# A change to a kernel

A Trainium2 kernel in raw Bass. Each change is traced through the code before it is run; then its result is given, and at the end why.

## The inputs

From the reference program:

~~~python
D_MODEL = 1024
BATCH = 1
SEQ = 256
DEPTH = 1
D_MIX = D_MODEL
ATTN_WIDTH = D_MIX // 2
N_DIFF_HEADS = 4
DIFF_HEAD_DIM = ATTN_WIDTH // (2 * N_DIFF_HEADS)
DIFF_V_DIM = 2 * DIFF_HEAD_DIM
ATTN_QK = N_DIFF_HEADS * 2 * DIFF_HEAD_DIM
POOL_WIDTH = D_MIX - ATTN_WIDTH
POOL_WINDOWS = (2, 4, 8, 16)
N_POOL_GROUPS = len(POOL_WINDOWS)
POOL_GROUP_DIM = POOL_WIDTH // N_POOL_GROUPS
D_IN_PROJ = 2 * ATTN_QK + ATTN_WIDTH + POOL_WIDTH
ROPE_THETA = 500000.0
ROPE_DIM = DIFF_HEAD_DIM // 4
Q_BLOCK = 128
N_EXPERTS = 32
TOP_K = 4
D_EXPERT = D_MODEL
SWIGLU_LIMIT = 7.0
SWIGLU_ALPHA = 1.702
MOE_BLOCK = 128
PLE_DIM = 256
EPS = 1e-6
N_Q_HEADS = 8
N_KV_HEADS = 2
GROUP = N_Q_HEADS // N_KV_HEADS
HEAD_DIM = 64
ROT_DIM = HEAD_DIM // 4
WINDOW = 128
ATTN_BLOCK = 128
ATTN_WIDTH_2 = N_Q_HEADS * HEAD_DIM
KV_WIDTH = N_KV_HEADS * HEAD_DIM
HGRN_HEADS = 4
HGRN_KEY_DIM = 128
HGRN_VAL_DIM = 128
HGRN_KEY_WIDTH = HGRN_HEADS * HGRN_KEY_DIM
HGRN_WIDTH = HGRN_HEADS * HGRN_VAL_DIM
def setup_inputs(seed=0):
    out = dict(first_inputs(seed))
    for name, value in second_inputs(seed + 1).items():
        if name != "x":
            out[name + "_2"] = value
    return out
def setup_inputs(seed=0):
    import zlib
    import numpy as np
    out = dict(_drawn_inputs(seed))
    spreads = {}
    factors = {'lam_k2': 5.372,
     'b_gate': 3.732,
     'b_up': 8.0,
     'b_down': 6.212,
     'ple_gate_norm': 6.747,
     'ple_post_norm': 5.24,
     'norm1_w_2': 4.134,
     'q_norm_w_2': 8.0,
     'k_norm_w_2': 7.299,
     'attn_sinks_2': 200.0,
     'hgrn_lower_bounds_2': 2.836,
     'hgrn_norm_w_2': 20.326,
     'b_router_group_2': 64.0,
     'b_router_expert_2': 64.0,
     'norm2_w_2': 8.0,
     'w_router_group_2': 3.638,
     'w_router_expert_2': 3.527,
     'w_gate_experts_2': 3.305,
     'w_up_experts_2': 3.115,
     'w_down_experts_2': 3.111}
    for name, (base, spread) in spreads.items():
        noise = np.random.default_rng([zlib.crc32(name.encode()), seed]).standard_normal(out[name].shape)
        drawn = base * np.exp(spread * noise) if base else spread * noise
        out[name] = __import__('jax').numpy.asarray(drawn.astype(out[name].dtype))
    for name, factor in factors.items():
        out[name] = (out[name] * factor).astype(out[name].dtype)
    return out
~~~

## The kernel

This version passes the check below. Parts that the changes do not touch are left out, as marked.

~~~python
import math
from contextlib import ExitStack
import numpy as np
import concourse.bass as bass
from concourse import mybir
from concourse.bass import ds
F32 = mybir.dt.float32
I32 = mybir.dt.int32
ALU = mybir.AluOpType
ACT = mybir.ActivationFunctionType
X = mybir.AxisListType.X
P = 128
T = 256
TT = T // P
D = 1024
DC = D // P
# ... lines 17 to 24 stand in the diff
ROPE_THETA = 500000.0
ROT = 16
SUB = 16
NSUB = T // SUB
LAMBDA_INIT = 0.8 - 0.6 * math.exp(-0.3 * 0)
A_NORM, F_NORM, G_NORM, N1_NORM, N2_NORM = range(5)
NORM_NTH = (1, 4, 5, 7, 10)
QK_NTH, SUB_NTH, EMB_NTH, QK2_NTH, HG_NTH = 2, 3, 6, 8, 9
def two_blocks(nc, w, out):
    ctx = ExitStack()
    sems = {}
    def sem(name):
        if name not in sems:
            sems[name] = ctx.enter_context(nc.semaphore(name))
        return sems[name]
    def sb(name, shape, dt=F32):
        return ctx.enter_context(nc.sbuf_tensor(name, shape, dt))
    with ctx:
        ring = sb("ring", [P, SLOTS, SLOT])
        h = sb("h", [P, TT, D])
        xs = sb("xs", [P, TT, D])
        xT = sb("xT", [P, DC, T])
        Z = sb("Z", [P, TT, 4864])
        scr = sb("scr", [P, 9216])
        ps = ctx.enter_context(nc.psum_tensor("ps", [P, 8, 512], F32))
        ident = sb("ident", [P, P])
        zeros = sb("zeros", [P, P])
        ones = sb("ones", [P, P])
        mask_own = sb("mask_own", [P, 2 * P])
        mask_win = sb("mask_win", [P, 2 * P])
        tri = sb("tri", [P, P])
        blk = sb("blk", [P, P])
        spread = sb("spread", [P, P + SUB - 1])
        iota = sb("iota", [P, CAP])
# ... lines 59 to 65 stand in the diff
        posf = sb("posf", [P, 2 * TT])
        ang = sb("ang", [P, 4, 8])
        red = sb("red", [P, 2, 4, 8])
        trig = sb("trig", [P, 2, 4, 8])
        qkw = sb("qkw", [P, 2, 64])
        qkw2 = sb("qkw2", [P, 2, 64])
        lams = sb("lams", [P, 4, 64])
        subln = sb("subln", [P, P])
        brt = sb("brt", [P, E])
        brt2 = sb("brt2", [P, 36])
        sinks = sb("sinks", [P, 8])
        lbc = sb("lbc", [P, 2, 4])
        lb = sb("lb", [P, 3, 4])
        hnorm = sb("hnorm", [P, P])
        st = sb("st", [P, 160])
        lst = sb("lst", [1, 48], I32)
        def bank(k):
            return ps[:, k, :]
# ... lines 84 to 86 left out
        qkT = scr[:, 0:2048].rearrange("p (g t) -> p g t", t=T)
        sc1 = scr[:, 2048:4096].rearrange("p (g k) -> p g k", k=T)
        sc0 = scr[:, 4096:5120].rearrange("p (g k) -> p g k", k=P)
        tmp = scr[:, 5120:6144]
        wT = scr[:, 6144:7680].rearrange("p (g q) -> p g q", q=P)
        poolT = scr[:, 7680:8704].rearrange("p (g t) -> p g t", t=T)
        poolM = Z[:, 0, 2048:4096].rearrange("p (s g t) -> p s g t", s=2, g=4)
        wpool = Z[:, 1, 2048:2560].rearrange("p (g d) -> p g d", g=4)
        pscale = Z[:, 1, 2560:3072]
        post = Z[:, 1, 3840:4864]
        bias_gu = Z[:, 0, 0:512]
        bias_dn = Z[0:E, 0, 2048:3072]
        act_g, act_t, act_h = (Z[:, 0, 3072 + 512 * k:3584 + 512 * k] for k in range(3))
        moe = Z[:, 1, :]
# ... lines 101 to 118 stand in the diff
        front = [cols("w_in", 512 * k, 512) for k in range(4)] + [cols("w_out", 512 * k, 512) for k in range(2)]
        def slot(s, c, n):
            return ring[:, s, 0:c * n].rearrange("p (c n) -> p c n", c=c)
        W2 = "w_in_2"
        middle = [(cols("w_ple_proj", 0, 1024), 4), (cols("w_ple_gate", 0, 512), 6), (cols("w_ple_gate", 512, 512), 8),
                  (cols(W2, 0, 512), 10), (cols(W2, 512, 256), 12), (cols(W2, 768, 512), 14),
# ... lines 125 to 132 left out
        HC = (4, 2)
        GATES = ("w_gate", "w_gate_experts_2")
        UPS = ("w_up", "w_up_experts_2")
        DOWNS = ("w_down", "w_down_experts_2")
# ... lines 137 to 139 left out
        def expert_loads(k, e, s0):
            def src(name, text, **sizes):
                return w[name][0, ds(e, 1)].rearrange(text, p=P, **sizes)
            if k == 0:
                loads = []
                for i, name in enumerate((GATES[0], UPS[0])):
                    for q in range(2):
                        v = src(name, "a (p c) n -> p (a c n)")
                        loads.append((s0 + 2 * i + q, ring[:, s0 + 2 * i + q, :], v[:, SLOT * q:SLOT * (q + 1)]))
                v = src(DOWNS[0], "a (j p c) n -> p j (a c n)", j=2)
                for j in range(2):
                    loads.append((s0 + 4 + j, ring[:, s0 + 4 + j, :], v[:, j, :]))
                return loads
            loads = []
            for q in range(2):
# ... lines 155 to 162 stand in the diff
        PAIR = (1, 2)
        NEXT = (["one_hot", "one_hot", "bias", "picked"], ["one_hot", "one_hot", "picked"])
        OWN = (["gated", "gated", "gate_min", "clip", "prod", "hidden", "hid"], ["gated", "gated", "prod", "hidden"])
        AHEAD = ("one_hot", "picked", "rows", "gathered", "turned")
        STEPS = {"act": ["rows", "sigmoid", "back", "hid", "y"], "pe": ["gathered", "turned", "back", "hid", "scattered"]}
        def count(k, q, who, step, p):
            if q[0] == "m":
                before = 0 if k == 0 else E + 1 if step in AHEAD else E
                return (2 if step in ("one_hot", "gated") else 1) * (p + 1 + before)
# ... lines 172 to 174 left out
        def done_by(q, who, step):
            return sem(f"m_{who}_{step}" if q[0] == "m" else q + who)
        def after(eng, k, q, who, step, p):
            eng.wait_ge(done_by(q, who, step), count(k, q, who, step, p))
# ... lines 179 to 205 left out
        def _(sp):
            for a in range(TT):
                sp.dma_start(h[:, a, :], w["x"][0, a * P:(a + 1) * P, :]).then_inc(sem("x_loaded"), 16)
            for k, name in enumerate(("attn_norm", "ffn_norm", "ple_gate_norm", "norm1_w_2", "norm2_w_2")):
                sp.dma_start(gcol[:, k, :], w[name][0].rearrange("(p c) -> p c", p=P)).then_inc(sem("gains_loaded"), 16)
            for s, (src, c, n) in enumerate(front):
                sp.dma_start(slot(s, c, n), src).then_inc(full[s], 16)
            def experts(k, first):
                for u in range(PAIR[k]):
                    for s, dst, src in expert_loads(k, u, PER[k] * u):
                        first(s)
                        sp.dma_start(dst, src).then_inc(full[s], 16)
                with sp.Fori(1, E // PAIR[k]) as n:
                    for u in range(PAIR[k]):
                        for s, dst, src in expert_loads(k, n * PAIR[k] + u, PER[k] * u):
                            sp.wait_ge(free[s], n + FREE0[k][s])
                            sp.dma_start(dst, src).then_inc(full[s], 16)
                sp.wait_ge(sem("list"), k + 1)
                n = sp.value_load(lst[0:1, 0:1], min_val=0, max_val=NLIST)
                with sp.If(n > 0):
                    with sp.Fori(0, n) as i:
                        e = sp.value_load(lst[0:1, ds(i + 1, 1)], min_val=0, max_val=E - 1)
                        seen = [0] * SLOTS
                        for s, dst, src in expert_loads(k, e, 0):
# ... lines 230 to 233 left out
                            sp.dma_start(dst, src).then_inc(sem(f"over_full{k}_{s}"), 16)
# ... lines 235 to 237 left out
            for i, ((src, c, n), _) in enumerate(middle):
# ... lines 239 to 243 left out
                sp.dma_start(slot(s, c, n), src).then_inc(full[s], 16)
            last_use = [max(x[1] for x in middle[s::SLOTS]) for s in range(SLOTS)]
            experts(1, lambda s: sp.wait_ge(sem("dense2"), last_use[s]))
            for a in range(TT):
                sp.wait_ge(sem("moe_out"), TT + a + 1)
# ... lines 249 to 251 left out
        def _(pool):
            done = [0]
            def step(ins):
                ins.then_inc(sem("pool_chain"), 1)
                done[0] += 1
                pool.wait_ge(sem("pool_chain"), done[0])
# ... lines 258 to 261 left out
            pool.affine_select(out=ident[:, :], in_=ident[:, :], compare_op=ALU.not_equal, fill=1.0, base=0,
                               pattern=[[-1, P]], channel_multiplier=1).then_inc(sem("ident"), 1)
            for k in range(ROT // 2):
                pool.memset(freq[:, k:k + 1], float(np.float32(ROPE_THETA) ** np.float32(-2 * k / ROT)))
# ... lines 266 to 273 left out
            select(mask_win[:, 0:P], ALU.is_gt, NEG, 0, [[1, P]], -1)
            select(tri[:, :], ALU.is_gt, 0.0, 0, [[1, P]], -1)
            select(blk[:, :], ALU.is_ge, 0.0, 0, [[-SUB, P // SUB], [0, SUB]], 1)
            select(blk[:, :], ALU.is_ge, 0.0, SUB - 1, [[SUB, P // SUB], [0, SUB]], -1)
            step(pool.iota(iota[:, :], pattern=[[1, CAP]], base=0, channel_multiplier=0,
# ... lines 279 to 286 stand in the diff
                for t in range(win - 1):
                    last = pool.memset(poolM[:, 0, g, t:t + 1], 1.0 / (t + 1))
                step(last)
                select(band, ALU.is_ge, 0.0, 0, [[-P, 2], [1, T]], -1)
                select(band, ALU.is_ge, 0.0, win - 1, [[P, 2], [-1, T]], 1)
            for s in range(2):
                v = poolM[:, s, :, s * P:(s + 1) * P]
                step(pool.tensor_tensor(v, v, ident[:, None, :].broadcast_to([P, 4, P]), ALU.subtract))
            pool.wait_ge(sem("ident"), 1)
            step(pool.tensor_tensor(sel[:, 0:E], ident[:, 0:E], ident[:, E:2 * E], ALU.add))
            for r in (2, 3):
                step(pool.tensor_tensor(sel[:, 0:E], sel[:, 0:E], ident[:, r * E:(r + 1) * E], ALU.add))
# ... lines 299 to 304 left out
            for dst, src in ((wrt[:, :, 0:E], w["w_router"][0].rearrange("(p c) e -> p c e", p=P)),
# ... lines 306 to 310 left out
                pool.dma_start(dst, src).then_inc(sem("router_loaded"), 16)
# ... lines 312 to 317 left out
            for dst, src in ((wrt[:, :, 0:4], w["w_router_group_2"][0].rearrange("(p c) e -> p c e", p=P)),
                             (wrt[:, :, 4:36], w["w_router_expert_2"][0].rearrange("(p c) e -> p c e", p=P))):
                pool.dma_start(dst, src).then_inc(sem("router_loaded"), 16)
        @block.scalar
        def _(act):
            def load(dst, src, name="small_loaded"):
                act.dma_start(dst, src, allow_slow_non_contiguous=src.shape[-1] * src.ap[-1][0] != src.shape[-1]).then_inc(sem(name), 16)
# ... lines 325 to 356 left out
            for j in range(8):
                act.wait_ge(sem("proj"), j + 1)
                act.copy(Z[:, j % 2, (j // 2) * 512:(j // 2 + 1) * 512], bank((4 + j) % 8)).then_inc(sem("z_copied"), 1)
# ... lines 360 to 363 left out
            for g in range(2):
                act.copy(poolT[:, 2 * g:2 * g + 2, :], bank(4 + g).rearrange("p (g t) -> p g t", g=2)).then_inc(sem("pool_copied"), 1)
# ... lines 366 to 380 left out
            act.copy(wT[:, 4:8, :], bank(5).rearrange("p (g q) -> p g q", g=4)).then_inc(sem("w_copied_act"), 1)
# ... lines 382 to 387 left out
            def experts(k, ready):
                norm((F_NORM, N2_NORM)[k], ready)
                if k == 1:
                    act.wait_ge(sem("group_max"), 1)
                    for a in range(TT):
                        act.activation(few[:, 100 + 4 * a:104 + 4 * a], logit[:, a, 0:4], ACT.Exp, bias=few[:, 8 + a:9 + a],
                                       accum_out=few[:, 12 + a:13 + a]).then_inc(sem("group_exp"), 1)
                act.wait_ge(sem("top"), k + 1)
                for a in range(TT):
                    act.activation(gat[:, a, :], logit[:, a, NR[k] - E:NR[k]], ACT.Exp, bias=few[:, a:a + 1])\
                        .then_inc(sem("gate_exp"), 1)
                if k == 0:
                    act.wait_ge(sem("gates_turned"), 1)
                    act.copy(gates_T, bank(7)[0:E, 0:T]).then_inc(sem("gates_copied"), 1)
                def sigmoid(q, p, n, s0):
                    if k == 0:
                        after(act, k, q, "dve", "gate_min", p)
# ... lines 405 to 424 stand in the diff
                    with act.Fori(0, E) as p:
                        sigmoid(q, p, p, 0)
                        leave_back(q, p)
                        leave_rows(q, p + 1)
                        leave_hid(q, p)
                        leave_y(q, p, p, 0)
                else:
                    def overlapped(p, n, s0, prev=None):
                        sigmoid(q, p, n, s0)
# ... lines 434 to 455 left out
            norm(G_NORM, lambda a: act.wait_ge(sem("moe_out"), a + 1))
            act.wait_ge(sem("p_turned"), 1)
            act.copy(pT, bank(4).rearrange("p (c t) -> p c t", c=2)).then_inc(sem("p_copied"), 1)
# ... lines 459 to 464 left out
            for b in range(4):
                n, a = b // 2, b % 2
                act.wait_ge(sem("dense2"), 5 + b)
                act.activation(xs[:, a, 512 * n:512 * (n + 1)], bank(4 + b), ACT.Sigmoid).then_inc(sem("ple_gate"), 1)
            norm(N1_NORM, lambda a: act.wait_ge(sem("embedded"), a + 1))
            def leave(i):
                act.wait_ge(sem("dense2"), 9 + i)
                b, a = bank(i % 4), i % 2
                if i < 2:
                    ins = act.copy(Z[:, a, 0:512].rearrange("p (i j d) -> p j i d", i=4, j=2),
                                   b.rearrange("p (j i d) -> p j i d", j=2, i=4))
                elif i < 4:
                    ins = act.copy(Z[:, a, 512:768], b[:, 0:256])
                elif i < 6:
                    ins = act.copy(hq[:, 512 * a:512 * (a + 1)], b)
                elif i < 8:
                    ins = act.activation(fg[:, 512 * a:512 * (a + 1)], b, ACT.Sigmoid)
                elif i < 12:
                    lo = 768 + 512 * ((i - 8) // 2)
                    ins = act.copy(Z[:, a, lo:lo + 512], b)
                else:
                    lo = 1792 + 512 * ((i - 12) // 2)
                    ins = act.activation(Z[:, a, lo:lo + 512], b, ACT.Sigmoid)
                ins.then_inc(sem("d2_copied"), 1)
# ... lines 489 to 495 left out
            act.activation(lb[:, 0, :], lb[:, 2, :], ACT.Sigmoid).then_inc(sem("lb_sig"), 1)
            act.wait_ge(sem("d2_copied"), 6)
            act.activation(xs[:, 0, :], hq, ACT.Sigmoid).then_inc(sem("q_sig"), 1)
# ... lines 499 to 501 left out
            for a in range(TT):
                act.activation(xs[:, 1, 512 * a:512 * (a + 1)], Z[:, a, 1280:1792], ACT.Sigmoid).then_inc(sem("g_sig"), 1)
# ... lines 504 to 517 left out
            act.copy(w_b[:, 0:512], bank(0)).then_inc(sem("oT_act"), 1)
# ... lines 519 to 526 left out
        def _(dve):
            done = [0]
            def step(ins):
                ins.then_inc(sem("dve_chain"), 1)
                done[0] += 1
                dve.wait_ge(sem("dve_chain"), done[0])
            tt, ts, stt = dve.tensor_tensor, dve.tensor_scalar, dve.scalar_tensor_tensor
            def norm(k):
                dve.wait_ge(sem("norm_sumsq"), 2 * (k + 1))
                ts(ms, ss, 1.0 / D, EPS, ALU.mult, ALU.add).then_inc(sem("mean_sq"), 1)
                dve.wait_ge(sem("root"), NORM_NTH[k])
                step(dve.reciprocal(rstd, rt))
                for a in range(TT):
                    ts(xs[:, a, :], h[:, a, :], rstd[:, a:a + 1], None, ALU.mult).then_inc(sem("norm_xs"), 1)
# ... lines 541 to 546 left out
            def head_rms(src, ngroup, width, junk, nth):
                step(tt(junk, src, src, ALU.mult))
                step(dve.tensor_reduce(qss[:, 0:ngroup], junk, X, ALU.add))
                ts(qms[:, 0:ngroup], qss[:, 0:ngroup], 1.0 / width, EPS, ALU.mult, ALU.add).then_inc(sem("mean_sq"), 1)
# ... lines 551 to 585 left out
            ts(red[:, :, :, :], red[:, :, :, :], pi, -pi, ALU.min, ALU.max).then_inc(sem("angles"), 1)
# ... lines 587 to 589 left out
            dve.tensor_reduce(lam[:, 0:2], lams[:, 0:4:2, :], X, ALU.add).then_inc(sem("lam_sums"), 1)
# ... lines 591 to 596 left out
            ts(qms, qss, 1.0 / 64, EPS, ALU.mult, ALU.add).then_inc(sem("mean_sq"), 1)
# ... lines 598 to 610 left out
            for a in range(TT):
                dve.wait_ge(sem("pool_y"), a + 1)
                tt(xs[:, a, 512:1024], bank(2 + a), pscale, ALU.mult).then_inc(sem("mix_ready"), 1)
# ... lines 614 to 620 left out
            ts(qss[:, 0:8], qrs[:, 0:8], -1.0, None, ALU.mult).then_inc(sem("row_max"), 1)
# ... lines 622 to 629 left out
            ts(qss[:, 8:16], qrs[:, 8:16], -1.0, None, ALU.mult).then_inc(sem("row_max"), 1)
# ... lines 631 to 648 left out
            for a in range(TT):
                tt(xs[:, a, 0:512].rearrange("p (g d) -> p g d", d=P), o[:, 4 * a:4 * a + 4, :],
                   subln[:, None, :].broadcast_to([P, 4, P]), ALU.mult).then_inc(sem("mix_ready"), 1)
# ... lines 652 to 660 left out
            def experts(k):
# ... lines 662 to 668 left out
                if k == 1:
# ... lines 670 to 681 left out
                    ts(few[:, 8:10], few[:, 4:6], -1.0, None, ALU.mult).then_inc(sem("group_max"), 1)
# ... lines 683 to 692 left out
                ts(few[:, 0:TT], top[:, :, 0], -1.0, None, ALU.mult).then_inc(sem("top"), 1)
# ... lines 694 to 696 left out
                step(dve.tensor_reduce(few[:, 2:4], gat[:, :, :], X, ALU.add))
                if k == 1:
                    dve.wait_ge(sem("group_exp"), TT)
                    step(tt(few[:, 2:4], few[:, 2:4], few[:, 12:14], ALU.mult))
                step(dve.reciprocal(few[:, 6:8], few[:, 2:4]))
                tt(gat[:, :, :], gat[:, :, :], few[:, 6:8, None].broadcast_to([P, TT, E]), ALU.mult)\
                    .then_inc(sem("gates"), 1)
                dve.wait_ge(sem("ranks"), k + 1)
# ... lines 705 to 727 stand in the diff
                        stage(dve, k, q, n, s0, "gate")
                        ts(act_g, bank(4), 7.0, None, ALU.min).then_inc(done_by(q, "dve", "gate_min"), 1)
                        stage(dve, k, q, n, s0, "up")
                        ts(act_h, bank(5), 7.0, -7.0, ALU.min, ALU.max).then_inc(done_by(q, "dve", "clip"), 1)
                        after(dve, k, q, "dve", "gate_min", p)
                        after(dve, k, q, "dve", "clip", p)
                        stt(out=act_h, in0=act_h, scalar=1.0, in1=act_g, op0=ALU.add, op1=ALU.mult)\
                            .then_inc(done_by(q, "dve", "prod"), 1)
                        after(dve, k, q, "dve", "prod", p)
                        after(dve, k, q, "act", "sigmoid", p)
# ... lines 738 to 746 stand in the diff
                        after(dve, k, q, "pe", "hid", p)
                        dve.tensor_copy(hid[:, 0:T], bank(5)[:, 0:T]).then_inc(done_by(q, "dve", "hid"), 1)
                q = f"m{k}_"
                choose(q, 0)
# ... lines 751 to 758 stand in the diff
                step(tt(few[0:E, 19:20], start, extra, ALU.add))
                within = few[0:E, 32:48]
                step(ts(few[0:E, 48:64], iota[0:E, 0:NLIST], few[0:E, 19:20], None, ALU.is_lt))
                step(ts(within, iota[0:E, 0:NLIST], start, None, ALU.is_ge))
                tt(within, within, few[0:E, 48:64], ALU.mult).then_inc(sem("within"), 1)
                dve.wait_ge(sem("rows"), k + 1)
                row = few[0:1, 64:112]
                step(dve.tensor_copy(row[:, 0:33], bank(5)[0:1, 96:129]))
                r1 = row[:, 17:33]
# ... lines 768 to 774 stand in the diff
                if k == 0:
                    with dve.Fori(0, E) as p:
                        gate(q, p, p, p)
                        choose(q, p + 1)
                        activate(q, p, p, 0)
                        choose_bias(q, p + 1)
                        leave(q, p)
                        gather(q, p + 1)
                    after(dve, k, q, "dve", "picked", E)
                else:
                    def overlapped(p, n, s0):
                        choose(q, p + 1)
                        if n is not None:
                            after(dve, k, q, "pe", "back", p - 1)
                        gate(q, p, p, p)
                        if n is not None:
                            after(dve, k, q, "pe", "hid", p - 1)
                        activate(q, p, n, s0)
# ... lines 793 to 796 left out
                        overlapped(2 * n + 2, n + 1, 0)
                    overlapped(E - 1, E // 2 - 1, 3)
                n = dve.value_load(lst[0:1, 0:1], min_val=0, max_val=NLIST)
                after(dve, k, q, "pe", "scattered", E - 1)
                q = f"o{k}_"
# ... lines 802 to 808 stand in the diff
                        gate(q, p, e, r)
                        activate(q, p, p, 0)
                        leave(q, p)
                        after(dve, k, q, "pe", "scattered", p)
                if k == 0:
                    dve.wait_ge(sem("down_bias"), 1)
                for a in range(TT):
                    tt(h[:, a, :], ps[:, 2 * a:2 * a + 2, :].rearrange("p b n -> p (b n)"), h[:, a, :], ALU.add)\
                        .then_inc(sem("moe_out"), 1)
            experts(0)
            norm(G_NORM)
            dve.wait_ge(sem("emb_sumsq"), 2)
            ts(ms, ss, 1.0 / D, EPS, ALU.mult, ALU.add).then_inc(sem("mean_sq"), 1)
            dve.wait_ge(sem("root"), EMB_NTH)
            step(dve.reciprocal(rstd, rt))
            for a in range(TT):
                step(stt(out=emb[:, a, :], in0=ps[:, 2 * a:2 * a + 2, :].rearrange("p b n -> p (b n)"),
                         scalar=rstd[:, a:a + 1], in1=post, op0=ALU.mult, op1=ALU.mult))
            for b in range(4):
                n, a = b // 2, b % 2
                r = slice(512 * n, 512 * (n + 1))
                dve.wait_ge(sem("ple_gate"), b + 1)
                step(tt(emb[:, a, r], emb[:, a, r], xs[:, a, r], ALU.mult))
                ins = tt(h[:, a, r], h[:, a, r], emb[:, a, r], ALU.add)
                if n == 0:
                    step(ins)
                else:
                    ins.then_inc(sem("embedded"), 1)
# ... lines 837 to 843 left out
            ts(qms[:, 0:20], qss[:, 0:20], 1.0 / 64, EPS, ALU.mult, ALU.add).then_inc(sem("mean_sq"), 1)
# ... lines 845 to 851 left out
            for k in range(3):
                dve.wait_ge(sem("qk_turned"), 4 + k + 1)
                if k < 2:
                    ins = dve.tensor_copy(qT2[:, :, k * P:(k + 1) * P], bank(4 + k).rearrange("p (i t) -> p i t", i=4))
                else:
                    ins = dve.tensor_copy(kT2, bank(6)[:, 0:T])
                ins.then_inc(sem("qk2_copied"), 1)
# ... lines 859 to 879 left out
            for a, sc in enumerate((sA0, sA1)):
# ... lines 881 to 884 left out
                ts(qss[:, 8 * a:8 * a + 8], m, -1.0, None, ALU.mult).then_inc(sem("row_max"), 1)
# ... lines 886 to 912 left out
            for a in range(TT):
                dve.wait_ge(sem("pv"), 2 + a + 1)
                tt(ao[:, a, :].rearrange("p (g d) -> p g d", d=64), bank(6 + a).rearrange("p (g d) -> p g d", d=64),
                   qrs[:, 8 * a:8 * a + 8, None].broadcast_to([P, 8, 64]), ALU.mult).then_inc(sem("branch_ready"), 1)
# ... lines 917 to 957 left out
            for g in range(2):
                tt(r_q[:, 512 * g:512 * (g + 1)].rearrange("p (g t) -> p g t", g=4), bank(4 + 2 * g).rearrange("p (g t) -> p g t", g=4),
                   blk[:, None, :].broadcast_to([P, 4, P]), ALU.mult).then_inc(sem("intra"), 1)
# ... lines 961 to 973 left out
            for b in range(4):
# ... lines 975 to 977 left out
                tt(xs[:, a, r], bank(b), Z[:, a, 1792 + 512 * n:2304 + 512 * n], ALU.mult).then_inc(sem("branch_a"), 1)
# ... lines 979 to 982 left out
            for b in range(4):
# ... lines 984 to 988 left out
                tt(xs[:, a, r], xs[:, a, r], t, ALU.add).then_inc(sem("mixed"), 1)
# ... lines 990 to 1000 left out
        def _(pe):
# ... lines 1002 to 1010 left out
            pe.wait_ge(sem("ident"), 1)
# ... lines 1012 to 1030 left out
            for k in range(4):
                for i in range(4):
                    lo = 512 * (k % 2) + P * i
# ... lines 1034 to 1059 left out
            for k, (a, kt) in enumerate(((0, 0), (1, 0), (1, 1))):
                pe.wait_ge(sem("w_ready"), a + 1)
                for i in range(4):
                    src = (sc0, sc1)[a][:, i, kt * P:(kt + 1) * P]
# ... lines 1064 to 1087 left out
            def experts(k):
                norm((F_NORM, N2_NORM)[k])
                pe.wait_ge(sem("norm_xT"), 4 * (F_NORM, N2_NORM)[k] + 4)
# ... lines 1091 to 1096 left out
                pe.wait_ge(sem("norm_xT"), 4 * (F_NORM, N2_NORM)[k] + 4)
# ... lines 1098 to 1105 left out
                    last = pe.matmul(bank(5)[0:E, 64:65], msk[:, a], ones[:, 0:1], start=a == 0, stop=a == TT - 1)
                last.then_inc(sem("ranks"), 1)
                if k == 0:
                    pe.wait_ge(sem("gates"), 1)
                    for a in range(TT):
                        last = pe.transpose(bank(7)[0:E, a * P:(a + 1) * P], gat[:, a], ident[:, :])
# ... lines 1112 to 1127 stand in the diff
                        last = pe.matmul(dst[CAP * j:CAP * (j + 1)], lhsT, rhs(j), start=start, stop=True,
                                         skip_group_check=True)
                    return last
                def gate_up(q, p, s0, filled, freed):
                    after(pe, k, q, "dve", "picked", p)
                    if k == 0:
                        after(pe, k, q, "dve", "bias", p)
                        for r in range(4):
                            rows32 = slice(E * r, E * (r + 1))
                            pe.matmul(bank(4 + r // 2)[CAP * (r % 2):CAP * (r % 2 + 1)], pick_bias[rows32, :], bias_gu[rows32, :],
                                      start=True, stop=True, skip_group_check=True)
                        for i, b in enumerate((4, 5)):
                            for s in range(2):
                                filled(2 * i + s)
                                v = slot(s0 + 2 * i + s, 4, 1024)
                                for c in range(4):
                                    last = halves(bank(b), picked[:, (2 * c + s) * CAP:(2 * c + s + 1) * CAP],
                                                  lambda j: v[:, c, 512 * j:512 * (j + 1)], False)
                                last.then_inc(freed(2 * i + s), 1)
                        return
                    for s in range(2):
# ... lines 1149 to 1190 stand in the diff
                    hid_turn(q, p)
                    down(q, p, s0, filled, freed)
                    scatter(q, p)
                def main(n, s0):
                    def filled(s):
                        pe.wait_ge(full[s0 + s], 16 * LOADS[k][s] * (n + 1) + 16 * FULL0[k][s0 + s])
                    return s0, filled, lambda s: free[s0 + s]
# ... lines 1198 to 1200 left out
                pe.wait_ge(sem("extra"), k + 1)
                pe.matmul(bank(5)[0:E, 72:73], tri[0:E, 0:E], few[0:E, 17:18], start=True, stop=True)\
                    .then_inc(sem("starts"), 1)
                pe.wait_ge(sem("within"), k + 1)
                row = bank(5)[0:1, 96:129]
                pe.matmul(row[:, 0:1], ones[0:E, 0:1], few[0:E, 17:18], start=True, stop=True)
                pe.matmul(row[:, 1:17], pcol[0:E, :], few[0:E, 32:48], start=True, stop=True)
                pe.matmul(row[:, 17:33], few[0:E, 18:19], few[0:E, 32:48], start=True, stop=True)\
                    .then_inc(sem("rows"), 1)
# ... lines 1210 to 1255 left out
                with pe.If(n > 0):
                    with pe.Fori(0, n) as p:
                        def filled(s):
                            pe.wait_ge(sem(f"over_full{k}_{s}"), 16 * LOADS[k][s] * (p + 1))
                        def freed(s):
                            return sem(f"over_free{k}_{s}")
# ... lines 1262 to 1287 left out
            for b in range(4):
# ... lines 1289 to 1291 left out
                dense(bank(4 + b), tile(a), lambda c: v[:, c, :], DC).then_inc(sem("dense2"), 1)
            norm(N1_NORM)
            pe.wait_ge(sem("norm_xT"), 4 * N1_NORM + 4)
            def project(i):
# ... lines 1296 to 1302 left out
                if i in (4, 5, 6, 7):
                    for x in range(2):
                        lo = (2 * a + x) * P
# ... lines 1306 to 1341 left out
            for k in range(6):
# ... lines 1343 to 1349 left out
                for i in range(4):
                    src = sA0[:, g0 + i, :] if k < 2 else sA1[:, g0 + i, (k // 2 - 1) * P:(k // 2) * P]
# ... lines 1352 to 1383 left out
            def update(i):
# ... lines 1385 to 1387 left out
                src = (ke_even, ke_odd)[i % 2]
# ... lines 1389 to 1392 left out
            def inter(i):
                pe.wait_ge(sem("state"), 4 * i)
                for n in range(4):
                    lo = (n % 2) * T + SUB * i
                    last = pe.matmul(bank(n // 2)[:, lo:lo + SUB], states[:, i % 4, n * P:(n + 1) * P],
                                     q_e[:, n * T + SUB * i:n * T + SUB * (i + 1)], start=False, stop=True,
                                     skip_group_check=True)
# ... lines 1400 to 1428 left out
            for n in range(4):
                for a in range(TT):
                    lo = n * T + a * P
# ... lines 1432 to 1464 left out
            for b in range(4):
# ... lines 1466 to 1468 left out
                dense(bank(4 + b), tile(a), lambda c: v[:, c, :], DC).then_inc(sem("dense2"), 1)
# ... lines 1470 to 1490 left out
~~~

## The check

Each version is built for the chip and then run in the instruction-level simulator with its race detector on. The run must end, and the outputs must be finite and agree with the reference within bounds. A version can fail by a data race, a semaphore race, a deadlock, NaN or inf, wrong values, a read of memory that it has not written, or a refusal by the build. The simulator fills memory that was never written with NaN and refuses most reads of bytes that still belong to an earlier tile.

## Change 1, to the kernel above

~~~diff
--- before.py
+++ after.py
@@ -17,8 +17,9 @@
 EPS = 1e-6
 NEG = -1.0e30
 E = 32
-CAP = 64
-ROUNDS = T // CAP
+CAP, CAP2 = 64, 32
+CAPS = (CAP, CAP2)
+ROUNDS = (T // CAP, T // CAP2)
 NLIST = 16
 SLOTS = 6
 SLOT = 4096
@@ -59,7 +60,7 @@
         sel = sb("sel", [P, E + 1])
         pcol = sb("pcol", [P, 1])
         par = sb("par", [P, 2])
-        thr = sb("thr", [P, ROUNDS - 1])
+        thr = sb("thr", [P, sum(ROUNDS) - 2])
         gcol = sb("gcol", [P, 5, DC])
         freq = sb("freq", [P, ROT // 2])
         posi = sb("posi", [P, 2 * TT], I32)
@@ -101,18 +102,18 @@
         wrt = moe[:, 0:288].rearrange("p (c e) -> p c e", c=DC)
         logit = moe[:, 288:360].rearrange("p (a e) -> p a e", a=TT)
         msk, gat, eqs, pre = (moe[:, 360 + 64 * k:424 + 64 * k].rearrange("p (a e) -> p a e", a=TT) for k in range(4))
-        rank = moe[:, 616:872].rearrange("p (a r) -> p a r", a=TT)
-        top = moe[:, 872:888].rearrange("p (a k) -> p a k", a=TT)
-        few = moe[:, 888:1000]
-        one_hot = moe[:, 1000:1128].rearrange("p (a s) -> p a s", a=TT)
-        gated = moe[:, 1128:1384].rearrange("p (a j s) -> p a j s", a=TT, j=2)
-        back = moe[:, 1384:1640]
-        picked = moe[:, 1640:2152]
-        hid = moe[:, 2152:2664]
-        y = moe[:, 2664:3176]
-        pick_bias = moe[:, 3176:3176 + CAP]
-        gates_T = moe[0:E, 3240:3240 + T]
-        rows = (scr[:, 1024:1536], moe[:, 3176:3688])
+        rank = moe[:, 616:1128].rearrange("p (a r) -> p a r", a=TT)
+        top = moe[:, 1128:1144].rearrange("p (a k) -> p a k", a=TT)
+        few = moe[:, 1144:1256]
+        one_hot = moe[:, 1256:1384].rearrange("p (a s) -> p a s", a=TT)
+        gated = moe[:, 1384:1640].rearrange("p (a n) -> p a n", a=TT)
+        back = moe[:, 1640:1896]
+        picked = moe[:, 1896:2408]
+        hid = moe[:, 2408:2920]
+        y = moe[:, 2920:3432]
+        pick_bias = moe[:, 3432:3432 + CAP]
+        gates_T = moe[0:E, 3496:3496 + T]
+        rows = (scr[:, 1024:1536], moe[:, 3432:3688])
         def cols(name, lo, n):
             src = w[name][0].rearrange("(p c) n -> p c n", p=P)
             return src[:, :, lo:lo + n], src.shape[1], n
@@ -155,8 +156,8 @@
                 for i, name in enumerate((GATES[1], UPS[1])):
                     v = src(name, "a (p c) n -> p (a c n)")
                     loads.append((s0 + q, ring[:, s0 + q, 2048 * i:2048 * (i + 1)], v[:, 2048 * q:2048 * (q + 1)]))
-            v = src(DOWNS[1], "a (j p c) n -> p j (a c n)", j=2)
-            loads.append((s0 + 2, ring[:, s0 + 2, :].rearrange("p (j n) -> p j n", j=2), v))
+            v = src(DOWNS[1], "a (j p) n -> p (a j) n")
+            loads.append((s0 + 2, ring[:, s0 + 2, :].rearrange("p (j n) -> p j n", j=4), v))
             return loads
         LOADS = ((1,) * 6, (2, 2, 1))
         LAST = ({"gate": 1, "up": 3, "down": 5}, {"gate_up": 1, "down": 2})
@@ -279,8 +280,10 @@
                            allow_small_or_imprecise_dtypes=True))
             step(pool.iota(pcol[:, :], pattern=[[1, 1]], base=0, channel_multiplier=1,
                            allow_small_or_imprecise_dtypes=True))
-            for k in range(ROUNDS - 1):
+            for k in range(ROUNDS[0] - 1):
                 pool.memset(thr[:, k:k + 1], float(CAP * (k + 1)))
+            for k in range(ROUNDS[1] - 1):
+                pool.memset(thr[:, ROUNDS[0] - 1 + k:ROUNDS[0] + k], float(CAP2 * (k + 1)))
             for g, win in enumerate((2, 4, 8, 16)):
                 band = poolM[:, :, g, :]
                 step(pool.memset(band, 1.0 / win))
@@ -405,20 +408,20 @@
                         act.activation(act_t, act_g, ACT.Sigmoid, scale=1.702).then_inc(done_by(q, "act", "sigmoid"), 1)
                     else:
                         stage(act, k, q, n, s0, "gate_up")
-                        act.activation(act_t[:, 0:256], bank(4)[:, 0:256], ACT.Sigmoid).then_inc(done_by(q, "act", "sigmoid"), 1)
+                        act.activation(act_t[:, 0:128], bank(4)[:, 0:128], ACT.Sigmoid).then_inc(done_by(q, "act", "sigmoid"), 1)
                 def leave_back(q, p):
                     after(act, k, q, "pe", "back", p)
                     act.copy(back, bank(7)[:, 0:T]).then_inc(done_by(q, "act", "back"), 1)
                 def leave_hid(q, p):
                     after(act, k, q, "pe", "hid", p)
-                    lo = T if k == 0 else 0
-                    act.copy(hid[:, lo:lo + T], bank(7)[:, T:2 * T]).then_inc(done_by(q, "act", "hid"), 1)
+                    lo, n = ((T, T), (0, P))[k]
+                    act.copy(hid[:, lo:lo + n], bank(7)[:, T:T + n]).then_inc(done_by(q, "act", "hid"), 1)
                 def leave_y(q, p, n, s0):
                     stage(act, k, q, n, s0, "down")
-                    act.copy(y, bank((7, 5)[k])).then_inc(done_by(q, "act", "y"), 1)
+                    act.copy(y[:, 0:(512, 256)[k]], bank((7, 5)[k])[:, 0:(512, 256)[k]]).then_inc(done_by(q, "act", "y"), 1)
                 def leave_rows(q, p):
                     after(act, k, q, "pe", "gathered", p)
-                    act.copy(rows[k], bank(6)).then_inc(done_by(q, "act", "rows"), 1)
+                    act.copy(rows[k], bank(6)[:, 0:(512, 256)[k]]).then_inc(done_by(q, "act", "rows"), 1)
                 q = f"m{k}_"
                 leave_rows(q, 0)
                 if k == 0:
@@ -705,23 +708,27 @@
                 base = pre
                 rk = bank(5)[:, 0:TT * E].rearrange("p (a e) -> p a e", a=TT)
                 step(stt(out=base, in0=rk, scalar=1.0, in1=msk[:, :, :], op0=ALU.add, op1=ALU.mult))
-                for r in range(ROUNDS):
-                    step(ts(rank[:, :, E * r:E * (r + 1)], base, -1.0 - CAP * r, None, ALU.add))
+                for r in range(ROUNDS[k]):
+                    step(ts(rank[:, :, E * r:E * (r + 1)], base, -1.0 - CAPS[k] * r, None, ALU.add))
                 def choose(q, r):
                     for a in range(TT):
-                        ts(one_hot[:, a], iota[:, :], rank[:, a, ds(r, 1)], None, ALU.is_equal)\
+                        ts(one_hot[:, a, 0:CAPS[k]], iota[:, 0:CAPS[k]], rank[:, a, ds(r, 1)], None, ALU.is_equal)\
                             .then_inc(done_by(q, "dve", "one_hot"), 1)
                 def choose_bias(q, e):
                     if k == 0:
                         dve.tensor_copy(pick_bias, sel[:, ds(e, 1)].broadcast_to([P, CAP])).then_inc(done_by(q, "dve", "bias"), 1)
                 def gather(q, p):
                     after(dve, k, q, "pe", "turned", p)
-                    tt(picked.rearrange("p (c j s) -> p c j s", c=4, j=2), bank(6).rearrange("p (c j s) -> p c j s", c=4, j=2),
-                       gcol[:, (F_NORM, N2_NORM)[k], :].rearrange("p (j c) -> p c j", j=2)[:, :, :, None].broadcast_to([P, 4, 2, CAP]),
-                       ALU.mult).then_inc(done_by(q, "dve", "picked"), 1)
+                    c = (4, 2)[k]
+                    by_chunk = dict(c=c, j=DC // c)
+                    tt(picked[:, 0:DC * CAPS[k]].rearrange("p (c j s) -> p c j s", **by_chunk),
+                       bank(6)[:, 0:DC * CAPS[k]].rearrange("p (c j s) -> p c j s", **by_chunk),
+                       gcol[:, (F_NORM, N2_NORM)[k], :].rearrange("p (j c) -> p c j", **by_chunk)[:, :, :, None]
+                       .broadcast_to([P, c, DC // c, CAPS[k]]), ALU.mult).then_inc(done_by(q, "dve", "picked"), 1)
                 def gate(q, p, e, r):
                     for a in range(TT):
-                        ts(gated[:, a], iota[:, None, :].broadcast_to([P, 2, CAP]), rank[:, a, ds(r, 1)],
+                        ts(gated[:, a].rearrange("p (j s) -> p j s", s=CAPS[k]),
+                           iota[:, None, 0:CAPS[k]].broadcast_to([P, P // CAPS[k], CAPS[k]]), rank[:, a, ds(r, 1)],
                            gat[:, a, ds(e, 1)], ALU.is_equal, ALU.mult).then_inc(done_by(q, "dve", "gated"), 1)
                 def activate(q, p, n, s0):
                     if k == 0:
@@ -738,9 +745,9 @@
                         tt(act_h, act_h, act_t, ALU.mult).then_inc(done_by(q, "dve", "hidden"), 1)
                     else:
                         after(dve, k, q, "act", "sigmoid", p)
-                        tt(act_g[:, 0:256], act_t[:, 0:256], bank(4)[:, 0:256], ALU.mult).then_inc(done_by(q, "dve", "prod"), 1)
+                        tt(act_g[:, 0:128], act_t[:, 0:128], bank(4)[:, 0:128], ALU.mult).then_inc(done_by(q, "dve", "prod"), 1)
                         after(dve, k, q, "dve", "prod", p)
-                        tt(act_h[:, 0:256], act_g[:, 0:256], bank(4)[:, 256:512], ALU.mult)\
+                        tt(act_h[:, 0:128], act_g[:, 0:128], bank(4)[:, 128:256], ALU.mult)\
                             .then_inc(done_by(q, "dve", "hidden"), 1)
                 def leave(q, p):
                     if k == 0:
@@ -751,8 +758,9 @@
                 choose_bias(q, 0)
                 cnt, extra, start = few[0:E, 16:17], few[0:E, 17:18], few[0:E, 18:19]
                 step(dve.tensor_copy(cnt, bank(5)[0:E, 64:65]))
-                step(ts(few[0:E, 20:20 + ROUNDS - 1], thr[0:E, :], cnt, None, ALU.is_lt))
-                dve.tensor_reduce(extra, few[0:E, 20:20 + ROUNDS - 1], X, ALU.add).then_inc(sem("extra"), 1)
+                over = few[0:E, 20:19 + ROUNDS[k]]
+                step(ts(over, thr[0:E, 0:ROUNDS[0] - 1] if k == 0 else thr[0:E, ROUNDS[0] - 1:], cnt, None, ALU.is_lt))
+                dve.tensor_reduce(extra, over, X, ALU.add).then_inc(sem("extra"), 1)
                 dve.wait_ge(sem("starts"), k + 1)
                 step(dve.tensor_copy(start, bank(5)[0:E, 72:73]))
                 dve.wait_ge(sem("extra"), k + 1)
@@ -768,7 +776,7 @@
                 step(tt(r1, iota[0:1, 0:NLIST], r1, ALU.subtract))
                 step(ts(r1, r1, 1.0, float(E), ALU.add, ALU.mult))
                 step(tt(r1, r1, row[:, 1:17], ALU.add))
-                step(ts(r1, r1, float(ROUNDS * E - 1), None, ALU.min))
+                step(ts(r1, r1, float(ROUNDS[k] * E - 1), None, ALU.min))
                 dve.tensor_copy(lst[0:1, 0:33], row[:, 0:33]).then_inc(sem("list"), 1)
                 dve.wait_ge(sem("gates"), k + 1)
                 gather(q, 0)
@@ -802,7 +810,7 @@
                 with dve.If(n > 0):
                     with dve.Fori(0, n) as p:
                         e = dve.value_load(lst[0:1, ds(p + 1, 1)], min_val=0, max_val=E - 1)
-                        r = dve.value_load(lst[0:1, ds(p + 17, 1)], min_val=0, max_val=ROUNDS * E - 1)
+                        r = dve.value_load(lst[0:1, ds(p + 17, 1)], min_val=0, max_val=ROUNDS[k] * E - 1)
                         choose(q, r)
                         choose_bias(q, e)
                         gather(q, p)
@@ -1112,16 +1120,18 @@
                     last.then_inc(sem("gates_turned"), 1)
                 def gather_rows(q, p):
                     after(pe, k, q, "dve", "one_hot", p)
+                    n, c = CAPS[k], (4, 2)[k]
                     for a in range(TT):
-                        for j in range(2):
-                            last = pe.matmul(bank(6)[CAP * j:CAP * (j + 1)].rearrange("p (q c) -> p q c", c=4), one_hot[:, a],
-                                             xs[:, a, :].rearrange("p (q c) -> p q c", c=DC)[:, :, 4 * j:4 * j + 4],
+                        for j in range(DC // c):
+                            last = pe.matmul(bank(6)[n * j:n * (j + 1), 0:P * c].rearrange("p (q c) -> p q c", c=c), one_hot[:, a, 0:n],
+                                             xs[:, a, :].rearrange("p (q c) -> p q c", c=DC)[:, :, c * j:c * (j + 1)],
                                              start=a == 0, stop=a == TT - 1, skip_group_check=True)
                     last.then_inc(done_by(q, "pe", "gathered"), 1)
                 def turn_rows(q, p):
                     after(pe, k, q, "act", "rows", p)
-                    for c in range(4):
-                        last = pe.transpose(bank(6)[:, c * P:(c + 1) * P], rows[k][:, c:512:4], ident[:, :])
+                    n = (4, 2)[k]
+                    for c in range(n):
+                        last = pe.transpose(bank(6)[:, c * P:(c + 1) * P], rows[k][:, c:n * P:n], ident[:, :])
                     last.then_inc(done_by(q, "pe", "turned"), 1)
                 def halves(dst, lhsT, rhs, start):
                     for j in range(2):
@@ -1149,42 +1159,58 @@
                         filled(s)
                         v = ring[:, s0 + s, :].rearrange("p (g c n) -> p g c n", g=2, c=4)
                         for c in range(4):
-                            chunk = 2 * c + s
-                            last = halves(bank(4).rearrange("p (g n) -> p g n", g=2),
-                                          picked[:, chunk * CAP:(chunk + 1) * CAP],
-                                          lambda j: v[:, :, c, 256 * j:256 * (j + 1)], s == 0 and c == 0)
+                            chunk = 4 * (c % 2) + 2 * s + c // 2
+                            for t in range(4):
+                                last = pe.matmul(bank(4)[CAP2 * t:CAP2 * (t + 1), 0:2 * P].rearrange("p (g n) -> p g n", g=2),
+                                                 picked[:, chunk * CAP2:(chunk + 1) * CAP2], v[:, :, c, P * t:P * (t + 1)],
+                                                 start=s == 0 and c == 0, stop=True, skip_group_check=True)
                         last.then_inc(freed(s), 1)
                 def back_turn(q, p):
                     after(pe, k, q, "dve", "gated", p)
                     for a in range(TT):
-                        last = pe.transpose(bank(7)[:, a * P:(a + 1) * P], gated[:, a].rearrange("p j s -> p (j s)"), ident[:, :])
+                        last = pe.transpose(bank(7)[:, a * P:(a + 1) * P], gated[:, a], ident[:, :])
                     last.then_inc(done_by(q, "pe", "back"), 1)
                 def hid_turn(q, p):
                     after(pe, k, q, "dve", "hidden", p)
-                    for c in range(HC[k]):
+                    for c in range(HC[0] if k == 0 else 0):
                         dst = bank(5)[:, c * P:(c + 1) * P] if c < HC[k] - 2 else bank(7)[:, T + c % 2 * P:T + (c % 2 + 1) * P]
                         last = pe.transpose(dst, act_h[:, c:FF[k] // 2:HC[k]], ident[:, :])
+                    if k == 1:
+                        last = pe.transpose(bank(7)[:, T:T + P], act_h[:, 0:P], ident[:, :])
                     last.then_inc(done_by(q, "pe", "hid"), 1)
                 def down(q, p, s0, filled, freed):
                     after(pe, k, q, "act", "hid", p)
-                    if k == 0:
-                        after(pe, k, q, "dve", "hid", p)
+                    if k == 1:
+                        filled(2)
+                        v = slot(s0 + 2, 4, 1024)
+                        for j in range(4):
+                            for t in range(4):
+                                last = pe.matmul(bank(5)[CAP2 * t:CAP2 * (t + 1), 0:T], hid[:, CAP2 * j:CAP2 * (j + 1)],
+                                                 v[:, j, T * t:T * (t + 1)], start=j == 0, stop=True, skip_group_check=True)
+                        last.then_inc(freed(2), 1)
+                        return
+                    after(pe, k, q, "dve", "hid", p)
                     for g in range(2):
-                        if k == 0 or g == 0:
-                            filled(4 + g if k == 0 else 2)
-                        v = slot(s0 + 4 + g, 4, 1024) if k == 0 else slot(s0 + 2, 4, 1024)[:, 2 * g:2 * g + 2, :]
-                        for c in range(HC[k]):
-                            last = halves(bank((7, 5)[k]), hid[:, c * P + CAP * g:c * P + CAP * (g + 1)],
+                        filled(4 + g)
+                        v = slot(s0 + 4 + g, 4, 1024)
+                        for c in range(HC[0]):
+                            last = halves(bank(7), hid[:, c * P + CAP * g:c * P + CAP * (g + 1)],
                                           lambda j: v[:, c, 512 * j:512 * (j + 1)], g == 0 and c == 0)
-                        if k == 0 or g == 1:
-                            last.then_inc(freed(4 + g if k == 0 else 2), 1)
+                        last.then_inc(freed(4 + g), 1)
                 def scatter(q, p):
                     after(pe, k, q, "act", "back", p)
                     after(pe, k, q, "act", "y", p)
-                    for a in range(TT):
-                        for j in range(2):
-                            last = pe.matmul(bank(2 * a + j), back[CAP * j:CAP * (j + 1), a * P:(a + 1) * P],
-                                             y[CAP * j:CAP * (j + 1), :], start=False, stop=True, skip_group_check=True)
+                    if k == 0:
+                        for a in range(TT):
+                            for j in range(2):
+                                last = pe.matmul(bank(2 * a + j), back[CAP * j:CAP * (j + 1), a * P:(a + 1) * P],
+                                                 y[CAP * j:CAP * (j + 1), :], start=False, stop=True, skip_group_check=True)
+                    else:
+                        for i in range(2 * 4):
+                            t, a = i % 4, (i // 4 + i) % TT
+                            r = slice(CAP2 * t, CAP2 * (t + 1))
+                            last = pe.matmul(bank(2 * a + t // 2)[:, T * (t % 2):T * (t % 2 + 1)], back[r, a * P:(a + 1) * P],
+                                             y[r, 0:T], start=False, stop=True, skip_group_check=True)
                     last.then_inc(done_by(q, "pe", "scattered"), 1)
                 def rest(q, p, s0, filled, freed):
                     after(pe, k, q, "act", "back", p)
~~~

### Trace

1. Hunks, in order.
   - Constants: `CAPS = (64, 32)`, `ROUNDS = (4, 8)`.
   - `thr` becomes [P, 10].
   - `moe` views: `rank` 616:1128, `top` to 1144, `few` to 1256, `one_hot` to 1384, `gated` to 1640 (now `a n`), `back` to 1896, `picked` to 2408, `hid` to 2920, `y` to 3432, `pick_bias` to 3496, `gates_T` to 3752, `rows[1]` 3432:3688.
   - `expert_loads`: down weights for k=1 become `(j p) n`.
   - Pool: seven more `thr` memsets.
   - ScalarE: sigmoid, hid, y and rows copies get narrower for k=1 (banks 4, 7, 5, 6).
   - VectorE: `rank`, `choose`, `gather`, `gate`, `activate`, threshold count, clamp and `value_load` bound.
   - PE: `gather_rows` and `turn_rows` (bank 6), `gate_up` (bank 4), `back_turn` and `hid_turn` (bank 7), `down` (bank 5), `scatter` (banks 0-3).

2. Space. Bytes per partition:
   - ring 98304, h, xs and xT 24576, Z 38912, scr 36864: 198656.
   - ident, zeros, ones 1536; masks 2048; tri, blk 1024; spread 572; iota 256: 204092.
   - sel 132, pcol 4, par 8, thr 40, gcol 160, freq 32, posi 16, posf 16: 204500.
   - ang, red, trig 640; qkw pair 1024; lams 1024; subln 512; brt 128; brt2 144; sinks 32; lbc and lb 80; hnorm 512; st 640; lst 192: 209428.

   This leaves about 3,400, and padding a few small tensors does not use that up.

3. Do the new `moe` views overlap? `rank` needs 2·8·32 = 512, and 1128−616 = 512. `gated` is 2·128 = 256. `pick_bias` (64) ends at 3496, where `gates_T` starts. `rows[1]` shares bytes with `pick_bias` and `gates_T`, which only k=0 uses. `post` starts at 3840, above 3752. Columns 3496:3752 are new for k=0. No other named view of `Z[:, 1]` printed beside `moe` lies there, but lines 84 to 86 are left out, so another owner cannot be excluded in print.

4. Threshold columns. Pool writes 0..2 with 64, 128, 192, then `thr[:, 3+k:4+k]` for k=0..6 with 32..224. k=0 reads 0:3 into `few[20:23]`; k=1 reads 3:10 into `few[20:27]`. Both widths match, and neither reaches `few[32]`. The memsets come before later chained steps; the handoff from Pool to VectorE is in left-out lines, and the new memsets sit where the old ones sat.

5. Overflow list. `NLIST` stays 16. An expert with count n adds ceil(n/32)−1, which is less than n/32. With two experts per token in block 2 there are 512 picks, so the sum stays below 16, the bound that 1024 picks at 64 rows gave block 1. With four per token it could exceed 16. The selection (lines 683 to 692) is left out. This stays open. `(i − start + 1)·32 + e` is clamped to 255, and `rank` has 256 columns per `a`.

6. Gather for k=1. For `j` = 0..3 the output is `bank(6)[32j:32j+32, 0:256]` from channels 2j and 2j+1 of feature q·8+channel. Each `start=a == 0` covers one quadrant of its own, so no open group's bits are cleared. The row copy is 256 to 256. Transpose `c` reads `rows[1][:, c:256:2]`, 128 columns, and leaves column c·128 + 32j + s. So block 4c+j holds channel 2j+c.
   The gain view `"p (j c) -> p c j"` with c=2, j=4 picks channel 2j+c, the same one. Shapes are [P, 2, 4, 32] on all three operands, with only one from PSUM.

7. `gate_up`. Slot s holds weight channels 4s..4s+3, as [g 2][c 4][n 512]. Channel 4s+c should sit in block 4·(c%2) + (4s+c)//2 = 4(c%2) + 2s + c//2, which is the code's `chunk`. First (s=0, c=0): 0. Middle (s=0, c=3): 4+1 = 5, which holds channel 3. Last (s=1, c=3): 4+2+1 = 7, channel 7.
   The four t write quadrants 0, 32, 64, 96 of bank 4, columns 0:256, with 128 gate and 128 up columns. M=32 at start 96 is a legal column tile. `start` is set once per quadrant. `freed(s)` is incremented on the last matmul of the slot, and by the TensorE page matmuls complete in program order.

8. Activation. The sigmoid reads gate columns 0:128; `prod` multiplies by the same columns, and `hidden` by 128:256, the up half. All 128 partitions of bank 4 in these columns are written, so no NaN enters. The transpose of `act_h[:, 0:P]` puts neuron n on partitions and 32t+s on columns of bank 7, 256:384. `leave_hid` takes `(0, P)`, thus `bank(7)[:, 256:384]` to `hid[:, 0:128]`. For k=0 the pair `(T, T)` gives the old copy.

9. `down`. Hidden unit is 128t+n. Weight row j·128+p is loaded at `v[:, j]`; `hid[:, 32j:32j+32]` is block j: the contraction agrees. The merge `(a j)` has a=1, j=4, with source and destination both [P, 4, 1024]. Output quadrant t holds columns 256t..256t+255, `start` only at j=0. `filled(2)` and `freed(2)` each run once per expert, matching `LOADS[1][2] = 1`. `y` copies 256 of 256. The k=0 branch keeps both its waits and its two `freed` increments; k=1 returns before the `"dve", "hid"` wait, which it never had.

10. `scatter`. `gated` repeats the 32 slots four times, so `back` rows 32t+s carry the same gates as `y` rows 32t+s. The order i=0..7 gives (t,a) = (0,0),(1,1),(2,0),(3,1),(0,1),(1,0),(2,1),(3,0): every pair once. Output column 256t is `bank(2a + t//2)` at 256·(t%2), correct. Both operands start at 32t.

11. Can different row tiles collide in scatter? Bank 2 takes row tile 1 at i=1 and row tile 0 at i=4; bank 0 takes tile 0 at i=0 and tile 1 at i=5. The PSUM page says two TensorE writes from different row tiles into one bank × quadrant, at once, collide. i=4 reuses row group 0 after i=0, while i=1 starts about 4 ns after i=0, so on silicon a small overlap is conceivable. No semaphore separates them, although the interleaving keeps neighbouring issues in distinct banks. In the simulator both belong to one engine, in program order. The skill does not say whether a simulator flags that; the spacing makes it a weaker suspicion, and it is not dismissed.

12. Semaphores. `choose` and `gate` still increment twice per pass, all others once. `hid_turn` for k=1 runs zero loop trips, then one transpose that sets `last`. `choose(q, E)` at the end reads rank column 32, inside 256. No wait was removed for either block.

13. Weighing. The index maps of steps 6 to 10 agree, shapes are legal, and counts are unchanged. Remaining risks are the row tiles sharing a bank in `scatter`, the unseen pick count against `NLIST`, and the unseen owner of columns 3496:3752. The riskiest new access is the `chunk` read in `gate_up`, closed by `4 * (c % 2) + 2 * s + c // 2`. The forecast is a pass.

Verdict before the run: it passes the check (chance of passing: 80 in 100).

### Result

The version failed with a data race.

~~~text
PsumBankConflict: PSUM bank conflict (core 0): PE WRITE(ps) and the earlier PE WRITE(ps) both use PSUM bank 2, partitions 0-31, and nothing orders them: the earlier instruction is PE instruction #3346 and engine PE is only synchronized with PE instructions through #3341. PSUM collision: two Tensor Engine matmuls from different row tiles (stationary operands at SBUF partitions 32 and 0, tiling mode 32x128) write the same PSUM bank quadrant (partitions 0-127 and 0-127) without ordering. The PE array runs different row tiles of one tiling mode concurrently; on trn2 this is NRT error 1004 (PSUM_COLLISION) at 4 or more fp32 columns per matmul and silently wrong sums at 1-2 columns.
Prior Instruction I-3739 :  PE Matmult out=[dt.float32@ps_set+1280:[[4096, 128], [1, 256]]] in=[dt.float32@Z_set+319080:[[9728, 32], [1, 256]], dt.float32@Z_set+317928:[[9728, 32], [1, 128]]] start_tensor_calc=False stop_tensor_calc=True tile_size=(32, 128) tile_position=(32, 0) 
Current Instruction I-3742 :  PE Matmult out=[dt.float32@ps_set+1024:[[4096, 128], [1, 256]]] in=[dt.float32@Z_set+7784:[[9728, 32], [1, 256]], dt.float32@Z_set+6632:[[9728, 32], [1, 128]]] start_tensor_calc=False stop_tensor_calc=True tile_size=(32, 128) tile_position=(0, 0) 
~~~

## Trying a fix

Step 11 found this: in `scatter`, bank 2 is written at `i` = 1 by the row tile at partition 32 (I-3739) and at `i` = 4 by the one at 0 (I-3742). PE is synchronized only through #3341, before #3346. A completion wait must divide the two passes.

~~~diff
--- before.py
+++ after.py
@@ -1208,4 +1208,7 @@
                     else:
                         for i in range(2 * 4):
+                            if i == 4:
+                                last.then_inc(sem("tiles_written"), 1)
+                                pe.wait_ge(sem("tiles_written"), p + (1 if q[0] == "m" else E + 1))
                             t, a = i % 4, (i // 4 + i) % TT
                             r = slice(CAP2 * t, CAP2 * (t + 1))
~~~

Each half of the loop now gives four row tiles four distinct banks, and the wait separates the halves. The next pass starts behind its `y`, which needs a `down` issued after this scatter. The new semaphore counts once per pass: E in the main loop, then on from E + 1 in the overflow loop, each increment after the preceding wait. Left over are the semaphore total, the unseen pick count against `NLIST`, and the unseen owner of columns 3496:3752. Chance of passing: 82 in 100.

The patched version passed the check.

The run confirms that a completion wait between the two halves of `scatter` clears the race; the patched version was not run on a chip. It cures the fault and gives up overlap across `i` = 3 and 4. "A completion wait must divide the two passes" is too strong: keeping each bank to one row tile would also do. That `y` orders successive scatters rested partly on left-out lines.

## Why change 1 failed

By the PSUM page of the Trainium skill, software must order writes from different row tiles of one tiling mode into one bank × quadrant; disjoint columns do not help. Before the change, each half of `back` kept to its own banks through `bank(2 * a + j)`. A chip is exposed too: the page measured error 1004 at 4 or more fp32 columns, and these writes have 256. How far this spaced pair overlaps there was not run.

The trace in hindsight. Step 11 found the exact pair, "Bank 2 takes row tile 1 at i=1 and row tile 0 at i=4", then played it down because "the interleaving keeps neighbouring issues in distinct banks". It took spacing for order. By its own estimate `i` = 4 may start when `i` = 0 leaves row group 0, while `i` = 1, begun about 4 ns later, still runs; two matmuls in between are no wait. Program order on one engine is no answer either, since row tiles run concurrently. The missing order was certain, not a "weaker suspicion".

The earlier code showed the guard: `bank(2 * a + j)` with `back[CAP * j:CAP * (j + 1), a * P:(a + 1) * P]` gave row tile 0 banks 0 and 2, and the row tile at partition 64 banks 1 and 3. The new `t // 2` breaks it by putting two row tiles in each bank. The patched version keeps that layout and adds the wait.

Step 13 then named the `chunk` read the riskiest, which its own arithmetic had closed.

To carry over. When a change splits a contraction into more row tiles (stationary operands at partitions 0, 32, 64, 96), list row tile and PSUM bank for every matmul between two waits. Two row tiles of one tiling mode in one bank × quadrant can collide unless the later matmul is issued behind an explicit drain or a wait that covers the earlier one's completion, however many matmuls to other banks lie between.
